# A change to a kernel

A Trainium2 kernel in Tile. Each change is traced through the code before it is run; then its result is given, and at the end why.

## The inputs

From the reference program:

~~~python
D_MODEL = 1024
BATCH = 1
SEQ = 1024
DEPTH = 1
HEAD_DIM = 64
D_MIX = 2 * D_MODEL
A_HEADS = D_MIX // 4 // HEAD_DIM
A_WIDTH = A_HEADS * HEAD_DIM
A_PATTERNS = ((128, 1), (512, 4), (2048, 16))
B_WIDTH = D_MIX // 2
B_HEADS = B_WIDTH // HEAD_DIM
B_GROUPS = 2
B_STATE = 128
B_CONV = 4
B_CHUNK = 128
C_HEADS = D_MIX // 4 // HEAD_DIM
C_KV_HEADS = 2
C_REP = C_HEADS // C_KV_HEADS
C_WIDTH = C_HEADS * HEAD_DIM
C_KV_WIDTH = C_KV_HEADS * HEAD_DIM
C_WINDOW = 128
BAND_BLOCK = 128
NORM_EPS = 1e-6
A_COLS = 4 * A_WIDTH
B_CONV_CH = B_WIDTH + 2 * B_GROUPS * B_STATE
B_COLS = B_WIDTH + B_CONV_CH + B_HEADS
C_COLS = 2 * C_WIDTH + 2 * C_KV_WIDTH
IN_COLS = A_COLS + B_COLS + C_COLS
kernel_name = "hymba_dilated_ssd_sinkswa_trunk"
_drawn_inputs = setup_inputs
def setup_inputs(seed: int = 0) -> dict:
    key = jax.random.key(seed)
    ks = jax.random.split(key, 16)
    f32 = jnp.float32
    x = jax.random.normal(ks[0], (BATCH, SEQ, D_MODEL), f32)
    c = jax.random.normal(ks[1], (BATCH, D_MODEL), f32)
    ada_w = jax.random.normal(ks[2], (DEPTH, D_MODEL, 3 * D_MODEL), f32) * (0.5 * D_MODEL ** -0.5)
    ada_b = jax.random.normal(ks[3], (DEPTH, 3 * D_MODEL), f32) * 0.02
    pre_norm_w = 1.0 + 0.02 * jax.random.normal(ks[4], (DEPTH, D_MODEL), f32)
    post_norm_w = 1.0 + 0.02 * jax.random.normal(ks[5], (DEPTH, D_MODEL), f32)
    w_in = jax.random.normal(ks[6], (DEPTH, D_MODEL, IN_COLS), f32) * D_MODEL ** -0.5
    conv_w = jax.random.normal(ks[7], (DEPTH, B_CONV, B_CONV_CH), f32) * B_CONV ** -0.5
    conv_b = 0.02 * jax.random.normal(ks[8], (DEPTH, B_CONV_CH), f32)
    dt0 = jnp.exp(jax.random.uniform(ks[9], (DEPTH, B_HEADS), f32,
                                     math.log(1e-3), math.log(1e-1)))
    dt_bias = dt0 + jnp.log(-jnp.expm1(-dt0))
    a_log = jnp.log(jax.random.uniform(ks[10], (DEPTH, B_HEADS), f32, 1.0, 16.0))
    d_skip = 1.0 + 0.02 * jax.random.normal(ks[11], (DEPTH, B_HEADS), f32)
    ssm_norm_w = 1.0 + 0.02 * jax.random.normal(ks[12], (DEPTH, B_WIDTH), f32)
    sinks = 0.5 * jax.random.normal(ks[13], (DEPTH, C_HEADS), f32)
    w_out = jax.random.normal(ks[14], (DEPTH, D_MIX, D_MODEL), f32) * D_MIX ** -0.5
    return {"x": x, "c": c, "ada_w": ada_w, "ada_b": ada_b, "pre_norm_w": pre_norm_w,
            "post_norm_w": post_norm_w, "w_in": w_in, "conv_w": conv_w, "conv_b": conv_b,
            "dt_bias": dt_bias, "a_log": a_log, "d_skip": d_skip, "ssm_norm_w": ssm_norm_w,
            "sinks": sinks, "w_out": w_out}
def setup_inputs(seed=0):
    import zlib
    import numpy as np
    out = dict(_drawn_inputs(seed))
    spreads = {}
    factors = {'pre_norm_w': 6.903,
     'post_norm_w': 22.452,
     'conv_b': 64.0,
     'd_skip': 200.0,
     'ssm_norm_w': 200.0,
     'sinks': 200.0}
    for name, (base, spread) in spreads.items():
        noise = np.random.default_rng([zlib.crc32(name.encode()), seed]).standard_normal(out[name].shape)
        drawn = base * np.exp(spread * noise) if base else spread * noise
        out[name] = __import__('jax').numpy.asarray(drawn.astype(out[name].dtype))
    for name, factor in factors.items():
        out[name] = (out[name] * factor).astype(out[name].dtype)
    return out
~~~

## The kernel

This version passes the check below. Parts that the changes do not touch are left out, as marked.

~~~python
import math
from contextlib import ExitStack
import numpy as np
import concourse.bass as bass
import concourse.tile as tile
from concourse import bacc, bass_isa, mybir
from concourse.bass_utils import run_bass_kernel_spmd
from concourse.masks import make_identity
from concourse._compat import with_exitstack
F32 = mybir.dt.float32
F32R = mybir.dt.float32r
AF = mybir.ActivationFunctionType
ALU = mybir.AluOpType
PSUM = bass.MemoryType.PSUM
DRAM = bass.MemoryType.DRAM
P = 128
SEQ = 1024
DM = 1024
NT = SEQ // P
KT = DM // P
IN_COLS = 5904
QA, KA, VA, ZA = 0, 512, 1024, 1536
ZB, XS, BB, CB, DT = 2048, 3072, 4096, 4352, 4608
# ... lines 24 to 45 stand in the diff
    return ap.bitcast(F32)
@with_exitstack
def trunk_kernel(ctx: ExitStack, tc, x, c, ada_w, ada_b, pre_w, post_w, w_in, conv_w, conv_b,
                 dt_bias, a_log, d_skip, ssm_w, sinks, w_out, consts, out):
    nc = tc.nc
    pe, act, dve, pool = nc.tensor, nc.scalar, nc.vector, nc.gpsimd
    const = ctx.enter_context(tc.tile_pool(name="const", bufs=1))
    dram = ctx.enter_context(tc.tile_pool(name="dram", bufs=1, space=DRAM))
    pp = ctx.enter_context(tc.tile_pool(name="pp", bufs=4, space=PSUM))
    pa = ctx.enter_context(tc.tile_pool(name="pa", bufs=2, space=PSUM))
    def bank(tag="s"):
        if tag == "pp":
            t = pp.tile([P, 512], F32, tag="pp", name="pp")
        else:
            t = pa.tile([P, 512], F32, tag=tag, name="pa_" + tag)
        return t
    ident = const.tile([P, P], F32, name="ident")
    make_identity(nc, ident)
    ones = const.tile([P, P], F32, name="ones")
    dve.memset(ones, 1.0)
    zeros = const.tile([P, P], F32, name="zeros")
    dve.memset(zeros, 0.0)
# ... lines 68 to 75 stand in the diff
    h_lo = [hpool.tile([P, SEQ], F32R, name=f"h_lo{i}") for i in range(KT)]
    wpool_cm = tc.tile_pool(name="wpool", bufs=2)
    wpool = wpool_cm.__enter__()
    w_in_v = w_in[0].rearrange("(kt p) n -> p kt n", p=P)
    def load_w(col0, n):
        raw = wpool.tile([P, KT, P], F32, tag="w_raw", name="w_raw")
        hi = wpool.tile([P, KT, P], F32R, tag="w_hi", name="w_hi", bufs=3)
        lo = wpool.tile([P, KT, P], F32R, tag="w_lo", name="w_lo", bufs=3)
        nc.sync.dma_start(raw[:, :, :n], w_in_v[:, :, col0:col0 + n])
        act.copy(hi[:, :, :n], raw[:, :, :n])
        dve.tensor_tensor(lo[:, :, :n], raw[:, :, :n], f32(hi[:, :, :n]), op=ALU.subtract)
        return hi, lo
    def proj_step(ps, hi, lo, kt):
        for i, (w, h) in enumerate(((hi, h_hi), (hi, h_lo), (lo, h_hi))):
            for b in range(2):
                pe.matmul(ps[b], w[:, kt, :], h[kt][:, b * 512:(b + 1) * 512],
                          start=(kt == 0 and i == 0), stop=(kt == KT - 1 and i == 2))
    def proj_t(col0):
        hi, lo = load_w(col0, P)
        ps = [bank("pp"), bank("pp")]
# ... lines 96 to 102 stand in the diff
            raw = wpool.tile([P, 3, 328], F32, tag="w_raw", name="wn_raw")
            o = 0
            for c0, m in pieces:
                nc.sync.dma_start(raw[:, :nk, o:o + m], w_in_v[:, k0:k0 + nk, c0:c0 + m])
                o += m
            hi = wpool.tile([P, 3, 328], F32R, tag="w_hi", name="wn_hi", bufs=3)
            act.copy(hi[:, :nk], raw[:, :nk])
            lo = wpool.tile([P, 3, 328], F32R, tag="w_lo", name="wn_lo", bufs=3)
            dve.tensor_tensor(lo[:, :nk], raw[:, :nk], f32(hi[:, :nk]), op=ALU.subtract)
            tiles.append((hi, lo))
        for tt in range(NT):
            ps = bank("pp")
            ts_ = slice(tt * P, (tt + 1) * P)
# ... lines 116 to 128 stand in the diff
    st = st_cm.__enter__()
    rows1 = st.tile([40, P], F32, name="rows1")
    nc.scalar.dma_start(rows1[0:8, :], c.rearrange("o (t p) -> (o t) p", p=P))
    nc.scalar.dma_start(rows1[8:16, :], pre_w.rearrange("o (t p) -> (o t) p", p=P))
    nc.scalar.dma_start(rows1[16:40, :], ada_b.rearrange("o (t p) -> (o t) p", p=P))
    x_v = x[0].rearrange("(tt p) d -> p tt d", p=P)
    x_sb = st.tile([P, NT, DM], F32, name="x_sb")
    for tt in range(NT):
        nc.sync.dma_start(x_sb[:, tt, :], x_v[:, tt, :])
    ps_c = bank()
    pe.transpose(ps_c[:, :40], rows1, ident[:40, :40])
    cols1 = const.tile([P, 40], F32, name="cols1")
    act.copy(cols1, ps_c[:, :40])
    c_th = st.tile([P, 8], F32, name="c_th")
    act.activation(c_th, cols1[:, 0:8], AF.Tanh, scale=0.5)
    dve.tensor_scalar(c_th, c_th, 1.0, 0.5, op0=ALU.add, op1=ALU.mult)
    c_act = const.tile([P, 8], F32, name="c_act")
# ... lines 146 to 148 left out
    scale_b1 = const.tile([P, 8], F32, name="scale_b1")
    dve.tensor_scalar(scale_b1, cols1[:, 24:32], 1.0, None, op0=ALU.add)
    ssq = st.tile([P, NT], F32, name="ssq")
    rstd = st.tile([P, NT], F32, name="rstd")
    for tt in range(NT):
        sq_junk = st.tile([P, DM], F32, tag="sq_junk", name="sq_junk")
        act.activation(sq_junk, x_sb[:, tt, :], AF.Square, accum_out=ssq[:, tt:tt + 1])
        pool.tensor_scalar(rstd[:, tt:tt + 1], ssq[:, tt:tt + 1], 1.0 / DM, EPS, op0=ALU.mult, op1=ALU.add)
        pool.tensor_tensor(rstd[:, tt:tt + 1], rstd[:, tt:tt + 1], mhalf, op=ALU.pow)
        dve.tensor_scalar(x_sb[:, tt, :], x_sb[:, tt, :], rstd[:, tt:tt + 1], None, op0=ALU.mult)
    ada_v = ada_w[0].rearrange("(kt p) n -> p kt n", p=P)
    first_w = [load_w(BB, P), load_w(CB, P)]
    first_ps = [[bank("pp"), bank("pp")] for _ in range(2)]
    for j in range(KT):
# ... lines 163 to 165 left out
        acc = st.tile([P, 2 * P], F32, tag="ada_acc", name="ada_acc", bufs=2)
        dve.tensor_scalar(acc, ada_t[:, 0], c_act[:, 0:1], None, op0=ALU.mult)
# ... lines 168 to 176 left out
        for b in range(2):
            ps_t = bank()
            for i in range(4):
                pe.transpose(ps_t[:, i * P:(i + 1) * P], x_sb[:, b * 4 + i, j * P:(j + 1) * P], ident)
            hs = slice(b * 512, (b + 1) * 512)
            act.activation(h_hi[j][:, hs], ps_t, AF.Identity, bias=sc[:, 0:1], scale=sc[:, 1:2])
            h_f = st.tile([P, 512], F32, tag="h_f", name="h_f", bufs=2)
            dve.tensor_scalar(h_f, ps_t, sc[:, 1:2], sc[:, 0:1], op0=ALU.mult, op1=ALU.add)
            dve.tensor_tensor(h_lo[j][:, hs], h_f, f32(h_hi[j][:, hs]), op=ALU.subtract)
        for (hi, lo), ps in zip(first_w, first_ps):
            proj_step(ps, hi, lo, j)
    st_cm.__exit__(None, None, None)
    bp_cm = tc.tile_pool(name="bpool", bufs=2)
    bp = bp_cm.__enter__()
    rows2 = bp.tile([68, P], F32, name="rows2", tag="rows2", bufs=1)
# ... lines 192 to 194 left out
    dsk = bp.tile([8, 2], F32, name="dsk", tag="dsk", bufs=1)
    nc.scalar.dma_start(dsk, d_skip.rearrange("o (t h) -> (o t) h", h=2))
    rows3 = bp.tile([8, P], F32, name="rows3", tag="rows3", bufs=1)
    dve.tensor_scalar(rows3.rearrange("t (h p) -> t h p", h=2), fap(dsk, 0, [[1, 2], [0, 64]]), 0.5, None,
                      op0=ALU.mult)
    ps_c = bank()
    pe.transpose(ps_c[:, 0:68], rows2, ident[:68, :68])
    pe.transpose(ps_c[:, 128:136], rows3, ident[:8, :8])
    cols2 = const.tile([P, 68], F32, name="cols2")
    act.copy(cols2, ps_c[:, 0:68])
    d_c = const.tile([P, 8], F32, name="d_c")
    act.copy(d_c, ps_c[:, 128:136])
    ssm_c = const.tile([P, 8], F32, name="ssm_c")
    dve.tensor_scalar(ssm_c, cols2[:, 60:68], 0.5, None, op0=ALU.mult)
    dtb = const.tile([P, 16], F32, name="dtb")
    nc.scalar.dma_start(dtb, row_bcast(dt_bias, 16))
    aneg = const.tile([P, 16], F32, name="aneg")
    nc.scalar.dma_start(aneg, row_bcast(a_log, 16))
    act.activation(aneg, aneg, AF.Exp)
    dve.tensor_scalar(aneg, aneg, -1.0, None, op0=ALU.mult)
    eps_c = const.tile([P, 1], F32, name="eps_c")
# ... lines 216 to 222 stand in the diff
            act.copy(raw[:, 3 + b * 512:3 + (b + 1) * 512], ps[b])
            act.activation(acc[:, hs], ps[b], AF.Identity, bias=cols2[:, 48 + ct:49 + ct],
                           scale=cols2[:, 36 + ct:37 + ct])
        for k in (2, 1, 0):
            dve.scalar_tensor_tensor(acc, raw[:, k:k + SEQ], cols2[:, 12 * k + ct:12 * k + ct + 1], acc,
                                     op0=ALU.mult, op1=ALU.add)
        th = raw[:, 3:3 + SEQ]
        act.activation(th, acc, AF.Tanh, scale=0.5)
        dve.scalar_tensor_tensor(dst, th, 1.0, acc, op0=ALU.add, op1=ALU.mult)
    def gate_tile(pool_, tag, bufs, col0):
        ps = proj_t(col0)
        g = pool_.tile([P, SEQ], F32, tag=tag, name=tag, bufs=bufs)
        for b in range(2):
            hs = slice(b * 512, (b + 1) * 512)
            act.activation(g[:, hs], ps[b], AF.Tanh, scale=0.5)
            dve.scalar_tensor_tensor(g[:, hs], g[:, hs], 1.0, ps[b], op0=ALU.add, op1=ALU.mult)
        return g
    def conv_group(g, first=None):
        bt = bp.tile([P, SEQ], F32, tag="bc", name="bt", bufs=3)
        conv_tile(first[0] if first else proj_t(BB + g * P), 8 + g, bt)
        ct = bp.tile([P, SEQ], F32, tag="bc", name="ct", bufs=3)
        conv_tile(first[1] if first else proj_t(CB + g * P), 10 + g, ct)
        xs = []
        for i in range(4):
            xt = bp.tile([P, SEQ], F32, tag="xs", name="xs", bufs=5)
            conv_tile(proj_t(XS + (4 * g + i) * P), 4 * g + i, xt)
            xs.append(xt)
# ... lines 250 to 258 stand in the diff
    dve.tensor_tensor(dt, dt, fap(dtb, 0, [[0, NT], [1, 16]]), op=ALU.add)
    sp_u = small("sp_u")
    dve.scalar_tensor_tensor(sp_u, dt, -1.0, dt, op0=ALU.mult, op1=ALU.max)
    act.activation(sp_u, sp_u, AF.Exp, scale=-1.0)
    sp_z = small("sp_z")
    dve.tensor_scalar(sp_z, sp_u, 2.0, None, op0=ALU.add)
    dve.reciprocal(sp_z, sp_z)
# ... lines 266 to 268 left out
    dve.tensor_scalar(sp_u, sp_q, 2.0 / 15.0, 2.0 / 13.0, op0=ALU.mult, op1=ALU.add)
    for n in (11, 9, 7, 5, 3, 1):
        dve.tensor_tensor(sp_u, sp_u, sp_q, op=ALU.mult)
        dve.tensor_scalar(sp_u, sp_u, 2.0 / n, None, op0=ALU.add)
    dve.tensor_tensor(sp_u, sp_u, sp_z, op=ALU.mult)
    dve.scalar_tensor_tensor(dt, dt, 0.0, sp_u, op0=ALU.max, op1=ALU.add)
    dta = small("dta")
    dve.tensor_tensor(dta, dt, fap(aneg, 0, [[0, NT], [1, 16]]), op=ALU.mult)
    dta_f = dta.rearrange("p t h -> p (t h)")
    acum = const.tile([P, NT, 16], F32, name="acum")
    acum_f = acum.rearrange("p t h -> p (t h)")
    ps_a = bank()
    pe.matmul(ps_a[:, 0:P], tri, dta_f, start=True, stop=True)
    act.copy(acum_f, ps_a[:, 0:P])
    ps_a2 = bank("o")
    pe.matmul(ps_a2[:, 0:P], ones, dta_f, start=True, stop=True)
    cd = const.tile([P, NT, 16], F32, name="cd")
    act.activation(cd.rearrange("p t h -> p (t h)"), ps_a2[:, 0:P], AF.Exp)
    dte = const.tile([P, NT, 16], F32, name="dte")
    dte_f = dte.rearrange("p t h -> p (t h)")
    dve.tensor_tensor(dte_f, ps_a2[:, 0:P], acum_f, op=ALU.subtract)
    act.activation(dte_f, dte_f, AF.Exp)
    dve.tensor_scalar(dt, dt, 0.125, None, op0=ALU.mult)
# ... lines 292 to 300 stand in the diff
        bn = bp.tile([P, NT, P], F32, tag="bn", name="bn", bufs=1)
        for b in range(2):
            ps = bank()
            for i in range(4):
                pe.transpose(ps[:, i * P:(i + 1) * P], bt[:, (4 * b + i) * P:(4 * b + i + 1) * P], ident)
            act.copy(bn[:, 4 * b:4 * b + 4, :].rearrange("p t n -> p (t n)"), ps)
        h = bp.tile([P, 512], F32, tag="h", name="h", bufs=1)
        for ch in range(NT):
            cs = slice(ch * P, (ch + 1) * P)
            ab = bp.tile([P, 8, P], F32, tag="ab", name="ab", bufs=3)
            nc.sync.dma_start(ab.rearrange("p h l -> p (h l)"),
                              bass.AP(tensor=at_dram.tensor, offset=at_dram[ch * 16 + h0:ch * 16 + h0 + 1, :].offset,
                                      ap=[[0, P], [1, 8 * P]]))
            if ch:
# ... lines 315 to 328 stand in the diff
            ps_x8 = ps_x.rearrange("p (h d) -> p h d", h=8)
            xdt = bp.tile([P, 8, 64], F32, tag="xdt", name="xdt")
            dve.tensor_tensor(xdt, ps_x8, fap(dt, ch * 16 + h0, [[1, 8], [0, 64]]), op=ALU.mult)
            if ch < NT - 1:
                xde = bp.tile([P, 8, 64], F32, tag="xde", name="xde")
                dve.tensor_tensor(xde, ps_x8, fap(dte, ch * 16 + h0, [[1, 8], [0, 64]]), op=ALU.mult)
            ps_d = bank()
            for i in range(4):
                for r in range(2):
                    pe.matmul(ps_d[64 * r:64 * r + 64, i * P:(i + 1) * P], xdt[:, 2 * i + r, :], ab[:, 2 * i + r, :],
                              start=True, stop=True)
            if ch:
# ... lines 341 to 352 stand in the diff
                if ch == 0:
                    dve.tensor_copy(h, ps_s)
                else:
                    h8 = h.rearrange("p (h d) -> p h d", h=8)
                    dve.tensor_tensor(h8, h8, fap(cd, ch * 16 + h0, [[1, 8], [0, 64]]), op=ALU.mult)
                    dve.tensor_tensor(h, h, ps_s, op=ALU.add)
# ... lines 359 to 381 stand in the diff
    ssd_group(1, *grp1)
    finish_group(1, grp1[2])
# ... lines 384 to 414 stand in the diff
            hs = slice(b * 512, (b + 1) * 512)
            act.copy(q[d:d + 64, hs], ps[b][r:r + 64, :])
            dve.tensor_tensor(q[64 - d:128 - d, hs], ps[b][r:r + 64, :], f32(q[d:d + 64, hs]), op=ALU.subtract)
# ... lines 418 to 568 stand in the diff
    op = ctx.enter_context(tc.tile_pool(name="opool", bufs=2))
    gpw = op.tile([P, DM], F32, tag="gpw", name="gpw", bufs=1)
    gacc = op.tile([P, DM], F32, tag="gacc", name="gacc", bufs=1)
    for k in range(KT):
# ... lines 573 to 576 left out
        else:
            dve.scalar_tensor_tensor(gacc, g_t, c_act[:, k:k + 1], gacc, op0=ALU.mult, op1=ALU.add)
    gb = op.tile([P, DM], F32, tag="g_t", name="gb")
    nc.scalar.dma_start(gb, bass.AP(tensor=ada_b.tensor, offset=ada_b[0:1, 2 * DM:].offset, ap=[[0, P], [1, DM]]))
    for b in range(2):
        hs = slice(b * 512, (b + 1) * 512)
        ps = bank()
        pe.matmul(ps, ones, gacc[:, hs], start=True, stop=True)
        dve.tensor_tensor(gpw[:, hs], ps, gb[:, hs], op=ALU.add)
    pw = op.tile([P, DM], F32, tag="g_t", name="pw")
    nc.scalar.dma_start(pw, row_bcast(post_w, DM))
# ... lines 588 to 590 left out
    for kt in order:
        raw = op.tile([P, DM], F32, tag="wo_raw", name="wo_raw")
        nc.sync.dma_start(raw, w_out[0][kt * P:(kt + 1) * P, :])
        hi = op.tile([P, DM], F32R, name=f"wo_hi{kt}", bufs=1)
        act.copy(hi, raw)
        lo = op.tile([P, DM], F32R, name=f"wo_lo{kt}", bufs=1)
        dve.tensor_tensor(lo, raw, f32(hi), op=ALU.subtract)
        wo[kt] = (hi, lo)
    def finish_rows(tt, ps):
        ysb = op.tile([P, DM], F32, tag="ysb", name="ysb")
        xr = op.tile([P, DM], F32, tag="xr", name="xr")
        nc.scalar.dma_start(xr, x_v[:, tt, :])
        sq = op.tile([P, 2], F32, tag="sq", name="sq")
        for b in range(2):
            hs = slice(b * 512, (b + 1) * 512)
            act.activation(ysb[:, hs], ps[b], AF.Square, accum_out=sq[:, b:b + 1])
            dve.tensor_tensor(ysb[:, hs], ps[b], gpw[:, hs], op=ALU.mult)
        rs = op.tile([P, 1], F32, tag="rs", name="rs")
        pool.tensor_tensor(rs, sq[:, 0:1], sq[:, 1:2], op=ALU.add)
        pool.tensor_scalar(rs, rs, 1.0 / DM, EPS, op0=ALU.mult, op1=ALU.add)
# ... lines 611 to 625 stand in the diff
                    hs = slice(b * 512, (b + 1) * 512)
                    for m, (s_, w_) in enumerate(((yh, hi), (yh, lo), (yl, hi))):
                        pe.matmul(pss[i][b], s_[:, i * P:(i + 1) * P], w_[:, hs],
                                  start=(n == 0 and m == 0), stop=(n == 15 and m == 2))
        for i in range(2):
            finish_rows(t0 + i, pss[i])
def kernel(x, c, ada_w, ada_b, pre_norm_w, post_norm_w, w_in, conv_w, conv_b, dt_bias, a_log, d_skip,
           ssm_norm_w, sinks, w_out):
    arrays = {"x": x, "c": c, "ada_w": ada_w, "ada_b": ada_b, "pre_norm_w": pre_norm_w, "post_norm_w": post_norm_w,
              "w_in": w_in, "conv_w": conv_w, "conv_b": conv_b, "dt_bias": dt_bias, "a_log": a_log,
              "d_skip": d_skip, "ssm_norm_w": ssm_norm_w, "sinks": sinks, "w_out": w_out,
              "consts": shape_constants()}
    arrays = {n: np.ascontiguousarray(a) for n, a in arrays.items()}
# ... lines 639 to 645 left out
~~~

## The check

Each version is built for the chip and then run in the instruction-level simulator with its race detector on. The run must end, and the outputs must be finite and agree with the reference within bounds. A version can fail by a data race, a semaphore race, a deadlock, NaN or inf, wrong values, a read of memory that it has not written, or a refusal by the build. The simulator fills memory that was never written with NaN and refuses most reads of bytes that still belong to an earlier tile. Tile gives a tile its slot at its first write; tiles of one tag take their slots in the order in which the code first writes them, while other ready work may be reordered; a deadlock over slots is found when the kernel is built.

## Change 1, to the kernel above

~~~diff
--- before.py
+++ after.py
@@ -24,22 +24,16 @@
 QC, ZC, KC, VC = 4624, 5136, 5648, 5776
 NEG = -1.0e30
 EPS = 1e-6
-MASKA_W = 1152
-MASKC_W = 256
-CONST_W = MASKA_W + MASKC_W + P
+BLK = 192
+NEAR_W, CLS_W = 256, 384
 def shape_constants():
     p = np.arange(P)[:, None]
-    d = np.arange(MASKA_W)[None, :] - P - p
-    mult = (
-        ((d >= 0) & (d <= 128)).astype(np.int64)
-        + ((d >= 0) & (d <= 512) & (d % 4 == 0))
-        + ((d >= 0) & (d <= 2048) & (d % 16 == 0))
-    )
-    mask_a = np.where(mult > 0, 8.0 * np.log(np.maximum(mult, 1)), NEG)
-    dc = np.arange(MASKC_W)[None, :] - p
-    mask_c = np.where((dc >= 0) & (dc <= 128), 0.0, NEG)
-    tri = (p <= np.arange(P)[None, :]).astype(np.float64)
-    return np.concatenate([mask_a, mask_c, tri], axis=1).astype(np.float32)
+    d = np.arange(NEAR_W)[None, :] - p
+    near = np.where((d >= 0) & (d <= 128), 0.0, NEG)
+    mult = ((d >= 0) & (d <= 128)).astype(np.int64) + ((d >= 0) & (d <= 512) & (d % 4 == 0))
+    cls = np.where(mult > 0, 8.0 * np.log(np.maximum(mult, 1)), NEG)
+    tri = np.where(d[:, :P] >= 0, 1.0, 0.0)
+    return np.concatenate([near, cls[:, :P], cls, tri], axis=1).astype(np.float32)
 def fap(ap, off, dims):
     return bass.AP(tensor=ap.tensor, offset=ap.offset + off, ap=[list(ap.ap[0])] + [list(d) for d in dims])
 def f32(ap):
@@ -68,8 +62,16 @@
     mhalf = const.tile([P, 1], F32, name="mhalf")
     dve.memset(mhalf, -0.5)
     tri = const.tile([P, P], F32, name="tri")
-    nc.scalar.dma_start(tri, consts[:, MASKA_W + MASKC_W:])
+    nc.scalar.dma_start(tri, consts[:, NEAR_W + CLS_W:])
     y_dram = [dram.tile([P, SEQ], F32, name=f"y_dram{i}") for i in range(16)]
+    z_dram = [dram.tile([P, SEQ], F32, name=f"z_dram{i}") for i in range(8)]
+    v_dram = dram.tile([SEQ, 6 * BLK], F32, name="v_dram")
+    l_dram = [dram.tile([2, SEQ], F32, name=f"l_dram{i}") for i in range(8)]
+    m_dram = [dram.tile([2, SEQ], F32, name=f"m_dram{i}") for i in range(4)]
+    r_dram = [dram.tile([2, SEQ], F32, name=f"r_dram{i}") for i in range(8)]
+    ss_dram = [dram.tile([1, SEQ], F32, name=f"ss_dram{i}") for i in range(2)]
+    rs_dram = [dram.tile([1, SEQ], F32, name=f"rs_dram{i}") for i in range(2)]
+    at_dram = dram.tile([P, P], F32, name="at_dram")
     hpool_cm = tc.tile_pool(name="hpool", bufs=1)
     hpool = hpool_cm.__enter__()
     h_hi = [hpool.tile([P, SEQ], F32R, name=f"h_hi{i}") for i in range(KT)]
@@ -96,7 +98,7 @@
         for kt in range(KT):
             proj_step(ps, hi, lo, kt)
         return ps
-    def proj_n(pieces, n, voff, dt_n):
+    def proj_n(pieces, n, evac):
         tiles = []
         for k0 in range(0, KT, 3):
             nk = min(3, KT - k0)
@@ -116,13 +118,9 @@
             for kt in range(KT):
                 hi, lo = tiles[kt // 3]
                 for i, (h, w) in enumerate(((h_hi, hi), (h_hi, lo), (h_lo, hi))):
-                    pe.matmul(ps[:, :n], h[kt][:, ts_], w[:, kt % 3, :],
+                    pe.matmul(ps[:, :n], h[kt][:, ts_], w[:, kt % 3, :n],
                               start=(kt == 0 and i == 0), stop=(kt == KT - 1 and i == 2))
-            if dt_n:
-                dve.tensor_copy(dt[:, tt, :], ps[:, :dt_n])
-            vst = wpool.tile([P, 328], F32, tag="vst", name="vst", bufs=1)
-            act.copy(vst[:, :n - dt_n], ps[:, dt_n:n])
-            nc.sync.dma_start(v_dram[tt * P:(tt + 1) * P, voff:voff + n - dt_n], vst[:, :n - dt_n])
+            evac(tt, ps)
     def row_bcast(ap, n):
         return bass.AP(tensor=ap.tensor, offset=ap.offset, ap=[[0, P], [1, n]])
     st_cm = tc.tile_pool(name="startup", bufs=1)
@@ -216,7 +214,7 @@
     dve.memset(eps_c, EPS)
     def conv_tile(ps, ct, dst):
         raw = bp.tile([P, SEQ + 4], F32, tag="conv_raw", name="conv_raw")
-        acc = bp.tile([P, SEQ], F32, tag="conv_acc", name="conv_acc")
+        acc = dst
         pool.memset(raw[:, 0:3], 0.0)
         for b in range(2):
             hs = slice(b * 512, (b + 1) * 512)
@@ -250,9 +248,16 @@
         return bt, ct, xs
     grp0 = conv_group(0, first_ps)
     dt = const.tile([P, NT, 16], F32, name="dt")
-    v_dram = dram.tile([SEQ, 640], F32, name="v_dram")
-    proj_n([(DT, 16), (VC, P), (VA, 184)], 328, 0, 16)
-    proj_n([(VA + 184, 328)], 328, 312, 0)
+    v_st1 = bp.tile([P, 632], F32, tag="v_st1", name="v_st1", bufs=1)
+    pool.memset(v_st1, 1.0)
+    def evac_n1(tt, ps):
+        dve.tensor_copy(dt[:, tt, :], ps[:, 0:16])
+        act.copy(fap(v_st1, 0, [[BLK, 2], [1, 64]]), fap(ps, 16, [[64, 2], [1, 64]]))
+        act.copy(fap(v_st1, P, [[BLK, 2], [1, 64]]), fap(ps, 16, [[64, 2], [1, 64]]))
+        act.copy(fap(v_st1, 2 * BLK, [[P, 2], [1, 64]]), fap(ps, 144, [[64, 2], [1, 64]]))
+        act.copy(v_st1[:, 3 * BLK:3 * BLK + 56], ps[:, 272:328])
+        nc.sync.dma_start(v_dram[tt * P:(tt + 1) * P, 0:632], v_st1)
+    proj_n([(DT, 16), (VC, P), (VA, 184)], 328, evac_n1)
     def small(name):
         t = bp.tile([P, NT, 16], F32, name=name, tag="sm_" + name, bufs=1)
         return t
@@ -292,9 +297,10 @@
     dve.tensor_tensor(dte, dte, dt, op=ALU.mult)
     ps_a3 = bank()
     pe.transpose(ps_a3[:, 0:P], acum_f, ident)
+    nacum = const.tile([P, NT, 16], F32, name="nacum")
+    dve.tensor_scalar(nacum, acum, -1.0, None, op0=ALU.mult)
     acum_t = bp.tile([P, P], F32, tag="acum_t", name="acum_t", bufs=1)
     act.copy(acum_t, ps_a3[:, 0:P])
-    at_dram = dram.tile([P, P], F32, name="at_dram")
     nc.sync.dma_start(at_dram, acum_t)
     def ssd_group(g, bt, ct, xs):
         h0 = 8 * g
@@ -315,14 +321,13 @@
                 e = bp.tile([P, 4, P], F32, tag="e", name="e")
                 for r in range(2):
                     act.activation(e[64 * r:64 * r + 64], fap(ab[64 * r:64 * r + 64], r * P, [[2 * P, 4], [1, P]]), AF.Exp)
-            dve.tensor_tensor(ab, ab, fap(acum, ch * 16 + h0, [[1, 8], [0, P]]), op=ALU.subtract)
-            dve.tensor_scalar(ab, ab, 0.0, None, op0=ALU.min)
-            act.activation(ab, ab, AF.Exp)
+            for i in range(8):
+                act.activation(ab[:, i, :], ab[:, i, :], AF.Exp, bias=nacum[:, ch, h0 + i:h0 + i + 1])
             ps_g = bank()
             pe.matmul(ps_g[:, 0:P], bt[:, cs], ct[:, cs], start=True, stop=True)
             gm = bp.tile([P, P], F32, tag="gm", name="gm")
             dve.tensor_tensor(gm, ps_g[:, 0:P], tri, op=ALU.mult)
-            dve.tensor_tensor(ab, ab, fap(gm, 0, [[0, 8], [1, P]]), op=ALU.mult)
+            dve.scalar_tensor_tensor(ab, ab, 1.0, fap(gm, 0, [[0, 8], [1, P]]), op0=ALU.min, op1=ALU.mult)
             ps_x = bank("o")
             for i in range(4):
                 pe.transpose(ps_x[:, i * P:(i + 1) * P], xs[i][:, cs], ident)
@@ -341,12 +346,12 @@
                 ps_o = bank("o")
                 for i in range(4):
                     pe.matmul(ps_o[:, i * P:(i + 1) * P], h[:, i * P:(i + 1) * P], ct[:, cs], start=True, stop=True)
-                dve.tensor_tensor(e.rearrange("p h l -> p (h l)"), ps_o, e.rearrange("p h l -> p (h l)"), op=ALU.mult)
+                e_f = e.rearrange("p h l -> p (h l)")
+                dve.tensor_tensor(e_f, ps_o, e_f, op=ALU.mult)
+                dve.tensor_tensor(e_f, ps_d, e_f, op=ALU.add)
             for i in range(4):
                 dve.scalar_tensor_tensor(xs[i][:, cs], xs[i][:, cs], d_c[:, 4 * g + i:4 * g + i + 1],
-                                         ps_d[:, i * P:(i + 1) * P], op0=ALU.mult, op1=ALU.add)
-                if ch:
-                    dve.tensor_tensor(xs[i][:, cs], xs[i][:, cs], e[:, i, :], op=ALU.add)
+                                         e[:, i, :] if ch else ps_d[:, i * P:(i + 1) * P], op0=ALU.mult, op1=ALU.add)
             if ch < NT - 1:
                 ps_s = bank()
                 pe.matmul(ps_s, bn[:, ch, :], xde.rearrange("p h d -> p (h d)"), start=True, stop=True)
@@ -359,23 +364,26 @@
     def finish_group(g, xs):
         ssum = bp.tile([P, SEQ], F32, tag="ssum", name="ssum", bufs=1)
         for i in range(4):
-            z2 = gate_tile(bp, "z2", 3, ZB + (4 * g + i) * P)
+            z2 = gate_tile(bp, "z2", 2, ZB + (4 * g + i) * P)
             dve.tensor_tensor(xs[i], xs[i], z2, op=ALU.mult)
             if i == 0:
                 act.activation(ssum, xs[i], AF.Square)
             else:
                 act.activation(z2, xs[i], AF.Square)
-                dve.tensor_tensor(ssum, ssum, z2, op=ALU.add)
-        rs = bp.tile([P, SEQ], F32, tag="z2", name="rs", bufs=3)
+                pool.tensor_tensor(ssum, ssum, z2, op=ALU.add)
+            nc.sync.dma_start(y_dram[4 + 4 * g + i], xs[i])
+        sr = bp.tile([1, SEQ], F32, tag="sr", name="sr", bufs=1)
         for b in range(2):
             hs = slice(b * 512, (b + 1) * 512)
             ps = bank()
-            pe.matmul(ps, ones, ssum[:, hs], start=True, stop=True)
-            act.activation(rs[:, hs], ps, AF.Sqrt, bias=eps_c, scale=1.0 / (4 * 512))
-            dve.reciprocal(rs[:, hs], rs[:, hs])
-        for i in range(4):
-            dve.scalar_tensor_tensor(xs[i], xs[i], ssm_c[:, 4 * g + i:4 * g + i + 1], rs, op0=ALU.mult, op1=ALU.mult)
-            nc.sync.dma_start(y_dram[4 + 4 * g + i], xs[i])
+            pe.matmul(ps[0:1, :], ones[:, 0:1], ssum[:, hs], start=True, stop=True)
+            act.copy(sr[:, hs], ps[0:1, :])
+        nc.sync.dma_start(ss_dram[g], sr)
+        st8 = const.tile([P, 8], F32, name=f"st8_{g}")
+        nc.sync.dma_start(st8, ss_dram[g].rearrange("o (p j) -> (o p) j", j=8))
+        dve.tensor_scalar(st8, st8, 1.0 / (4 * 512), EPS, op0=ALU.mult, op1=ALU.add)
+        pool.tensor_tensor(st8, st8, fap(mhalf, 0, [[0, 8]]), op=ALU.pow)
+        nc.sync.dma_start(rs_dram[g].rearrange("o (p j) -> (o p) j", j=8), st8)
     ssd_group(0, *grp0)
     finish_group(0, grp0[2])
     grp1 = conv_group(1)
@@ -384,31 +392,37 @@
     bp_cm.__exit__(None, None, None)
     ap_cm = tc.tile_pool(name="apool", bufs=2)
     ap = ap_cm.__enter__()
-    mask_a = ap.tile([P, MASKA_W], F32, tag="mask_a", name="mask_a", bufs=1)
-    nc.sync.dma_start(mask_a, consts[:, 0:MASKA_W])
-    mask_c = ap.tile([P, MASKC_W], F32, tag="mask_c", name="mask_c", bufs=1)
-    nc.sync.dma_start(mask_c, consts[:, MASKA_W:MASKA_W + MASKC_W])
-    sink_b = ap.tile([P, 8], F32, tag="sink_b", name="sink_b", bufs=1)
+    masks = ap.tile([P, NEAR_W + CLS_W], F32, tag="masks", name="masks", bufs=1)
+    nc.sync.dma_start(masks, consts[:, 0:NEAR_W + CLS_W])
+    sink_b = const.tile([P, 8], F32, name="sink_b")
     nc.scalar.dma_start(sink_b, row_bcast(sinks, 8))
-    sink8 = ap.tile([P, 8], F32, tag="sink8", name="sink8", bufs=1)
+    sink8 = const.tile([P, 8], F32, name="sink8")
     dve.tensor_scalar(sink8, sink_b, 8.0, None, op0=ALU.mult)
-    v_v = v_dram.rearrange("(tt p) n -> p tt n", p=P)
-    def v_tile(cols, dup):
-        w = 64 if dup else P
-        vh = ap.tile([P, NT, 192], F32R, tag="v_hi", name="v_hi")
-        vl = ap.tile([P, NT, 192], F32R, tag="v_lo", name="v_lo")
-        dve.tensor_copy(vh[:, :, 64:128], fap(ones, 0, [[0, NT], [1, 64]]))
-        dve.tensor_copy(vl[:, :, 64:128], fap(zeros, 0, [[0, NT], [1, 64]]))
-        for b in range(2):
-            bs = slice(4 * b, 4 * b + 4)
-            stg = ap.tile([P, 4, w], F32, tag="v_st", name="v_st", bufs=1)
-            nc.sync.dma_start(stg, v_v[:, bs, cols:cols + w])
-            for r in range(2):
-                o = 128 * r
-                src = stg if dup else stg[:, :, 64 * r:64 * r + 64]
-                act.copy(vh[:, bs, o:o + 64], src)
-                dve.tensor_tensor(vl[:, bs, o:o + 64], src, f32(vh[:, bs, o:o + 64]), op=ALU.subtract)
-        return vh, vl
+    k_lo = []
+    for d in (0, 64):
+        kl = ap.tile([P, SEQ], F32R, tag=f"k_lo{d}", name=f"k_lo{d}", bufs=1)
+        for i in range(8):
+            dve.tensor_copy(kl[64 - d:128 - d, i * P:(i + 1) * P], zeros[64 - d:128 - d, :])
+        k_lo.append(kl)
+    v_st2 = ap.tile([P, 520], F32, tag="v_st2", name="v_st2", bufs=1)
+    pool.memset(v_st2, 1.0)
+    def evac_n2(tt, ps):
+        act.copy(v_st2[:, 0:8], ps[:, 0:8])
+        act.copy(v_st2[:, 72:136], ps[:, 8:72])
+        for i in range(2):
+            act.copy(fap(v_st2, 136 + BLK * i, [[P, 2], [1, 64]]), fap(ps, 72 + P * i, [[64, 2], [1, 64]]))
+        nc.sync.dma_start(v_dram[tt * P:(tt + 1) * P, 632:1152], v_st2)
+    proj_n([(VA + 184, 328)], 328, evac_n2)
+    def v_near(blk):
+        v = ap.tile([P, NT, BLK], F32, tag="v", name="v_near", bufs=3)
+        nc.sync.dma_start(v, v_dram.rearrange("(tt p) n -> p tt n", p=P)[:, :, blk * BLK:(blk + 1) * BLK])
+        return v
+    def v_class(blk):
+        v = ap.tile([P, NT, BLK], F32, tag="v", name="v_class", bufs=3)
+        src = v_dram.rearrange("(kb p r) n -> p kb r n", p=P, r=4)
+        for kb in range(2):
+            nc.sync.dma_start(v[:, 4 * kb:4 * kb + 4, :], src[:, kb, :, blk * BLK:(blk + 1) * BLK])
+        return v
     def q_stack(ps, r, d):
         q = ap.tile([P, SEQ], F32R, tag="q_st", name="q_st", bufs=3)
         for b in range(2):
@@ -418,151 +432,138 @@
         return q
     def k_stacks(ps, d):
         kh = ap.tile([P, SEQ], F32R, tag="k_hi", name="k_hi")
-        kl = ap.tile([P, SEQ], F32R, tag="k_lo", name="k_lo")
-        o = 64 - d
-        for i in range(8):
-            pool.tensor_copy(kl[o:o + 64, i * P:(i + 1) * P], zeros[o:o + 64, :])
+        kl = k_lo[d // 64]
         for b in range(2):
             hs = slice(b * 512, (b + 1) * 512)
             act.copy(kh[d:d + 64, hs], ps[b][d:d + 64, :])
-            act.copy(kh[o:o + 64, hs], ps[b][d:d + 64, :])
+            act.copy(kh[64 - d:128 - d, hs], ps[b][d:d + 64, :])
             dve.tensor_tensor(kl[d:d + 64, hs], ps[b][d:d + 64, :], f32(kh[d:d + 64, hs]), op=ALU.subtract)
         return kh, kl
-    def split_p(t, sizes):
-        res = []
-        ends = np.cumsum(sizes)
-        for m, e_ in zip(sizes, ends):
-            o = int(e_) - m
-            ph = ap.tile([P, 512], F32R, tag="p_hi", name="p_hi", bufs=3)
-            act.copy(ph[:, :m], t[:, o:o + m])
-            pl = ap.tile([P, 512], F32R, tag="p_lo", name="p_lo", bufs=3)
-            dve.tensor_tensor(pl[:, :m], t[:, o:o + m], f32(ph[:, :m]), op=ALU.subtract)
-            res.append((ph, pl))
-        return res
-    def pv(dst, vh, vl, kb, r, ph, pl, start, stop):
-        lo_v = vl[:, kb, 64:192] if r else vl[:, kb, 0:64]
-        lo_d = dst if r else dst[0:64]
-        st_ = vh[:, kb, 64 * r:64 * r + 128]
-        pe.matmul(dst, st_, ph, start=start, stop=False, skip_group_check=True)
-        pe.matmul(dst, st_, pl, start=False, stop=False, skip_group_check=True)
-        pe.matmul(lo_d, lo_v, ph, start=False, stop=stop, skip_group_check=True)
-    def scores(dst, kh, kl, kb, q, qs):
-        ks = slice(kb * P, (kb + 1) * P)
-        pe.matmul(dst, kh[:, ks], q[:, qs], start=True, stop=False)
-        pe.matmul(dst, kl[:, ks], q[:, qs], start=False, stop=True)
-    def head_c(head, q, kh, kl, vh, vl, y):
-        r = head % 2
-        t = ap.tile([P, 2 * SEQ], F32, tag="t", name="t")
+    def attn_head(r, q, ks, vn, vc, o_dst, l_dst, sink=None, m_dst=None):
+        kh, kl = ks
+        t = ap.tile([P, 27 * P], F32, tag="t", name="t")
+        co = 15 * P
+        def scores(dst, k_ap, q_ap):
+            for i, k in enumerate((kh, kl)):
+                pe.matmul(dst, k_ap(k), q_ap, start=(i == 0), stop=(i == 1))
         for kp in range(4):
             ps = bank()
             for i in range(2):
                 kb = 2 * kp + i
                 n = P if kb == 7 else 256
-                scores(ps[:, 256 * i:256 * i + n], kh, kl, kb, q, slice(kb * P, kb * P + n))
+                scores(ps[:, 256 * i:256 * i + n], lambda k: k[:, kb * P:(kb + 1) * P], q[:, kb * P:kb * P + n])
             if kp < 3:
-                dve.tensor_tensor(t[:, 512 * kp:512 * kp + 512], ps, fap(mask_c, 0, [[0, 2], [1, 256]]), op=ALU.add)
+                dve.tensor_tensor(t[:, 512 * kp:512 * kp + 512], ps, fap(masks, 0, [[0, 2], [1, 256]]), op=ALU.add)
             else:
-                dve.tensor_tensor(t[:, 1536:1792], ps[:, 0:256], mask_c, op=ALU.add)
-                dve.tensor_tensor(t[:, 1792:1920], ps[:, 256:384], mask_c[:, 0:P], op=ALU.add)
-        for b in range(2):
+                dve.tensor_tensor(t[:, 1536:1792], ps[:, 0:256], masks[:, 0:256], op=ALU.add)
+                dve.tensor_tensor(t[:, 1792:1920], ps[:, 256:384], masks[:, 0:P], op=ALU.add)
+        if vc is not None:
+            for c_ in range(4):
+                ps = bank()
+                q_ap = fap(q, c_, [[4, 256]])
+                for kb in range(2):
+                    scores(ps[:, 256 - 256 * kb:512 - 256 * kb], lambda k: fap(k, 512 * kb + c_, [[4, P]]), q_ap)
+                dve.tensor_tensor(t[:, co + CLS_W * c_:co + CLS_W * (c_ + 1)], ps[:, P:512],
+                                  masks[:, NEAR_W:NEAR_W + CLS_W], op=ALU.add)
+        for b in range(2):
+            hs = slice(512 * b, 512 * b + 512)
             mx = ap.tile([P, 512], F32, tag="mx", name="mx")
             mb = ap.tile([P, 512], F32, tag="mb", name="mb")
-            j0 = 4 * b
-            if b == 0:
-                dve.tensor_copy(mx[:, 0:P], t[:, 0:P])
-                dve.tensor_tensor(mx[:, P:512], fap(t, P, [[256, 3], [1, P]]), fap(t, 256, [[256, 3], [1, P]]), op=ALU.max)
+            near0 = 7 * P * b
+            n_near = 3 + b
+            prev, diag = (fap(t, P + 768 * b + P * i, [[256, n_near], [1, P]]) for i in range(2))
+            mxn = mx if b else mx[:, P:512]
+            if sink is not None:
+                dve.scalar_tensor_tensor(mxn, prev, sink8[:, sink:sink + 1], diag, op0=ALU.max, op1=ALU.max)
             else:
-                dve.tensor_tensor(mx, fap(t, 7 * P, [[256, 4], [1, P]]), fap(t, 8 * P, [[256, 4], [1, P]]), op=ALU.max)
+                dve.tensor_tensor(mxn, prev, diag, op=ALU.max)
+            if vc is None:
+                if b == 0:
+                    dve.tensor_scalar(mx[:, 0:P], t[:, 0:P], sink8[:, sink:sink + 1], None, op0=ALU.max)
+            else:
+                if b == 0:
+                    early = fap(t, co + P, [[1, P], [CLS_W, 4]])
+                    dve.tensor_tensor(mx[:, P:512], mx[:, P:512], fap(t, co + P + 32, [[1, 96], [CLS_W, 4]]), op=ALU.max)
+                    dve.tensor_tensor(mx[:, 0:P], t[:, 0:P], fap(t, co + P, [[1, 32], [CLS_W, 4]]), op=ALU.max)
+                else:
+                    dve.tensor_tensor(mx, mx, fap(t, co, [[1, P], [CLS_W, 4]]), op=ALU.max)
+                    dve.tensor_tensor(mx, mx, fap(t, co + 256, [[1, P], [CLS_W, 4]]), op=ALU.max)
             pool.partition_all_reduce(mb, mx, P, bass_isa.ReduceOp.max)
-            dve.tensor_scalar(mb, mb, sink8[:, head:head + 1], None, op0=ALU.max)
-            act.activation(mx, mb, AF.Exp, bias=sink_b[:, head:head + 1], scale=-0.125)
             if b == 0:
                 dve.tensor_tensor(t[:, 0:P], t[:, 0:P], mb[:, 0:P], op=ALU.subtract)
-                tv, mv = fap(t, P, [[256, 3], [P, 2], [1, P]]), fap(mb, P, [[P, 3], [0, 2], [1, P]])
-                lo, hi = 0, 7 * P
+            tv = fap(t, P + 768 * b, [[256, n_near], [P, 2], [1, P]])
+            dve.tensor_tensor(tv, tv, fap(mb, 0 if b else P, [[P, n_near], [0, 2], [1, P]]), op=ALU.subtract)
+            nv = t[:, near0:near0 + (8 if b else 7) * P]
+            act.activation(nv, nv, AF.Exp, scale=0.125)
+            if vc is not None:
+                if b == 0:
+                    tv = fap(t, co + P, [[CLS_W, 4], [1, P]])
+                    mv = fap(mb, 0, [[1, 4], [4, P]])
+                else:
+                    tv = fap(t, co, [[CLS_W, 4], [256, 2], [1, P]])
+                    mv = fap(mb, 0, [[1, 4], [0, 2], [4, P]])
+                dve.tensor_tensor(tv, tv, mv, op=ALU.subtract)
+                act.activation(tv, tv, AF.Exp, scale=0.125)
+            o_ps = bank("o")
+            vs = slice(64 * r, 64 * r + 128)
+            mm = []
+            if b == 0:
+                near = [(0, 0, 2), (1, 2, 2), (2, 4, 2), (3, 6, 1)]
             else:
-                tv, mv = fap(t, 7 * P, [[256, 4], [P, 2], [1, P]]), fap(mb, 0, [[P, 4], [0, 2], [1, P]])
-                lo, hi = 7 * P, 15 * P
-            dve.tensor_tensor(tv, tv, mv, op=ALU.subtract)
-            act.activation(t[:, lo:hi], t[:, lo:hi], AF.Exp, scale=0.125)
-            o_ps = bank("o")
-            if b == 0:
-                sizes = [512, 384]
-                mm = [(0, 0, 2, 0, 0), (1, 1, 2, 0, 2), (2, 2, 2, 1, 0), (3, 3, 1, 1, 2)]
-            else:
-                sizes = [384, 512, 128]
-                mm = [(3, 0, 1, 0, 0), (4, 0, 2, 0, 1), (5, 1, 2, 1, 0), (6, 2, 2, 1, 2), (7, 3, 1, 2, 0)]
-            pieces = split_p(t[:, lo:hi], sizes)
-            for i, (kb, col, n, pc, off) in enumerate(mm):
-                ph, pl = (a[:, off * P:(off + n) * P] for a in pieces[pc])
-                pv(o_ps[:, col * P:(col + n) * P], vh, vl, kb, r, ph, pl, i == 0, i == len(mm) - 1)
-            hs = slice(512 * b, 512 * b + 512)
-            rv, rl = slice(64 * r, 64 * r + 64), slice(64 - 64 * r, 128 - 64 * r)
-            dve.tensor_tensor(mx[rv], o_ps[rl], mx[rv], op=ALU.add)
-            dve.tensor_scalar(mx[rv], mx[rv], 2.0, None, op0=ALU.mult)
-            dve.reciprocal(mx[rv], mx[rv])
-            dve.tensor_tensor(y[rv, hs], y[rv, hs], mx[rv], op=ALU.mult)
-            dve.tensor_tensor(y[rv, hs], y[rv, hs], o_ps[rv], op=ALU.mult)
-    def head_a(qt, q, kh, kl, vh, vl, r):
-        nb = 2 * qt + 2
-        qs = slice(qt * 256, qt * 256 + 256)
-        t = ap.tile([P, 2 * SEQ], F32, tag="t", name="t")
-        for kp in range(nb // 2):
-            ps = bank()
-            for i in range(2):
-                scores(ps[:, 256 * i:256 * i + 256], kh, kl, 2 * kp + 1 - i, q, qs)
-            x0 = 256 * qt - P * (2 * kp + 1) + P
-            dve.tensor_tensor(t[:, 512 * kp:512 * kp + 512], ps, fap(mask_a, x0, [[P, 2], [1, 256]]), op=ALU.add)
-        n = nb * 256
-        mx = ap.tile([P, 512], F32, tag="mx", name="mxa")
-        mb = ap.tile([P, 256], F32, tag="mb", name="mba")
-        w = 512 if qt else 256
-        dve.tensor_tensor(mx[:, 0:w], t[:, 0:w], t[:, w:2 * w], op=ALU.max)
-        for o in range(2 * w, n, w):
-            dve.tensor_tensor(mx, mx, t[:, o:o + w], op=ALU.max)
-        if qt:
-            dve.tensor_tensor(mx[:, 0:256], mx[:, 0:256], mx[:, 256:512], op=ALU.max)
-        pool.partition_all_reduce(mb, mx[:, 0:256], P, bass_isa.ReduceOp.max)
-        tv = t[:, 0:n].rearrange("p (b q) -> p b q", q=256)
-        dve.tensor_tensor(tv, tv, fap(mb, 0, [[0, nb], [1, 256]]), op=ALU.subtract)
-        act.activation(t[:, 0:n], t[:, 0:n], AF.Exp, scale=0.125)
-        o_ps = bank("o")
-        for kp, (ph, pl) in enumerate(split_p(t, [512] * (n // 512))):
-            for i in range(2):
-                pv(o_ps[:, 0:256], vh, vl, 2 * kp + 1 - i, r, ph[:, 256 * i:256 * i + 256], pl[:, 256 * i:256 * i + 256],
-                   kp == 0 and i == 0, kp == nb // 2 - 1 and i == 1)
-        return o_ps
+                near = [(3, 7, 1), (4, 8, 2), (5, 10, 2), (6, 12, 2), (7, 14, 1)]
+            for kb, blk, n in near:
+                col = max(kb - 4 * b, 0)
+                mm.append((o_ps[:, col * P:(col + n) * P], vn[:, kb, vs], t[:, blk * P:(blk + n) * P]))
+            if vc is not None:
+                for c_ in range(4):
+                    for kb in range(1 + b):
+                        off = co + CLS_W * c_ + (P + P * b if kb == 0 else 0)
+                        mm.append((fap(o_ps, c_, [[4, P]]), vc[:, 4 * kb + c_, vs], t[:, off:off + P]))
+            for i, (dst, st_, mv) in enumerate(mm):
+                pe.matmul(dst, st_, mv, start=(i == 0), stop=(i == len(mm) - 1), skip_group_check=True)
+            osb = ap.tile([P, 512], F32, tag="osb", name="osb")
+            act.copy(osb, o_ps)
+            nc.sync.dma_start(o_dst[64 * r:64 * r + 64, hs], osb[64 * r:64 * r + 64])
+            nc.sync.dma_start(l_dst[r:r + 1, hs], osb[64 - 64 * r:65 - 64 * r])
+            if m_dst is not None:
+                nc.sync.dma_start(m_dst[r:r + 1, hs], mb[0:1])
+    def rows8(d):
+        return d.rearrange("h (p j) -> p h j", j=8)
+    def denominators(pr, sink=None):
+        lr = ap.tile([P, 2, 8], F32, tag="lr", name="lr")
+        nc.sync.dma_start(lr, rows8(l_dram[pr]))
+        if sink is not None:
+            mr = ap.tile([P, 2, 8], F32, tag="mr", name="mr")
+            nc.sync.dma_start(mr, rows8(m_dram[pr - 4]))
+            dve.scalar_tensor_tensor(mr, mr, -0.125, fap(sink_b, sink, [[1, 2], [0, 8]]), op0=ALU.mult, op1=ALU.add)
+            act.activation(mr, mr, AF.Exp)
+            dve.tensor_tensor(lr, lr, mr, op=ALU.add)
+        dve.tensor_scalar(lr, lr, 2.0, None, op0=ALU.mult)
+        dve.reciprocal(lr, lr)
+        nc.sync.dma_start(rows8(r_dram[pr]), lr)
     ps_k = proj_t(KC)
     k_c = [k_stacks(ps_k, 0), k_stacks(ps_k, 64)]
     for pr in range(4):
         kv = pr // 2
         if pr % 2 == 0:
-            v_c = v_tile(64 * kv, True)
-        y = gate_tile(ap, "y", 2, ZC + pr * P)
+            v_c = v_near(kv)
         ps_q = proj_t(QC + pr * P)
         for r in range(2):
             q = q_stack(ps_q, 64 * r, 64 * kv)
-            head_c(2 * pr + r, q, *k_c[kv], *v_c, y)
-        nc.sync.dma_start(y_dram[12 + pr], y)
+            attn_head(r, q, k_c[kv], v_c, None, y_dram[12 + pr], l_dram[4 + pr], sink=2 * pr + r, m_dst=m_dram[pr])
+        denominators(4 + pr, sink=2 * pr)
     for pr in range(4):
-        v_a = v_tile(P + pr * P, False)
+        vn, vc = v_near(2 + pr), v_class(2 + pr)
         ps_k = proj_t(KA + pr * P)
         ks = [k_stacks(ps_k, 0), k_stacks(ps_k, 64)]
         ps_q = proj_t(QA + pr * P)
-        qq = [q_stack(ps_q, 0, 0), q_stack(ps_q, 64, 64)]
-        y = gate_tile(ap, "y", 2, ZA + pr * P)
-        for qt in range(4):
-            hs = slice(qt * 256, qt * 256 + 256)
-            o_e = head_a(qt, qq[0], *ks[0], *v_a, 0)
-            rr = ap.tile([P, 256], F32, tag="rr", name="rr", bufs=1)
-            act.mul(rr[0:64], o_e[64:128, 0:256], 2.0)
-            o_o = head_a(qt, qq[1], *ks[1], *v_a, 1)
-            act.mul(rr[64:128], o_o[0:64, 0:256], 2.0)
-            dve.reciprocal(rr, rr)
-            dve.tensor_tensor(y[:, hs], y[:, hs], rr, op=ALU.mult)
-            dve.tensor_tensor(y[0:64, hs], y[0:64, hs], o_e[0:64, 0:256], op=ALU.mult)
-            dve.tensor_tensor(y[64:128, hs], y[64:128, hs], o_o[64:128, 0:256], op=ALU.mult)
-        nc.sync.dma_start(y_dram[pr], y)
+        for r in range(2):
+            q = q_stack(ps_q, 64 * r, 64 * r)
+            attn_head(r, q, ks[r], vn, vc, y_dram[pr], l_dram[pr])
+        denominators(pr)
+    for pr in range(8):
+        g = gate_tile(ap, "z_st", 2, (ZA + pr * P) if pr < 4 else (ZC + (pr - 4) * P))
+        nc.sync.dma_start(z_dram[pr], g)
     ap_cm.__exit__(None, None, None)
     wpool_cm.__exit__(None, None, None)
     hpool_cm.__exit__(None, None, None)
@@ -611,15 +612,36 @@
         pool.tensor_tensor(rs, rs, mhalf, op=ALU.pow)
         dve.scalar_tensor_tensor(xr, ysb, rs, xr, op0=ALU.mult, op1=ALU.add)
         nc.sync.dma_start(out[0][tt * P:(tt + 1) * P, :], xr)
+    rsb = []
+    for g in range(2):
+        t = op.tile([P, SEQ], F32, name=f"rsb{g}", bufs=1)
+        nc.scalar.dma_start(t, row_bcast(rs_dram[g], SEQ))
+        rsb.append(t)
+    def branch_rows(kt, c0, n):
+        yr = op.tile([P, n], F32, tag="y_raw", name="y_raw", bufs=4)
+        nc.sync.dma_start(yr, y_dram[kt][:, c0:c0 + n])
+        if 4 <= kt < 12:
+            dve.scalar_tensor_tensor(yr, yr, ssm_c[:, kt - 4:kt - 3], rsb[(kt - 4) // 4][:, c0:c0 + n],
+                                     op0=ALU.mult, op1=ALU.mult)
+        else:
+            pr = kt if kt < 4 else kt - 8
+            zr = op.tile([P, n], F32, tag="z_raw", name="z_raw", bufs=3)
+            nc.sync.dma_start(zr, z_dram[pr][:, c0:c0 + n])
+            rr = op.tile([P, n], F32, tag="r_raw", name="r_raw", bufs=3)
+            for h_ in range(2):
+                src = r_dram[pr][h_:h_ + 1, c0:c0 + n]
+                nc.sync.dma_start(rr[64 * h_:64 * h_ + 64], bass.AP(tensor=src.tensor, offset=src.offset, ap=[[0, 64], [1, n]]))
+            dve.tensor_tensor(yr, yr, zr, op=ALU.mult)
+            dve.tensor_tensor(yr, yr, rr, op=ALU.mult)
+        yh = op.tile([P, n], F32R, tag="y_hi", name="y_hi", bufs=4)
+        act.copy(yh, yr)
+        yl = op.tile([P, n], F32R, tag="y_lo", name="y_lo", bufs=4)
+        dve.tensor_tensor(yl, yr, f32(yh), op=ALU.subtract)
+        return yh, yl
     for t0 in range(0, NT, 2):
         pss = [[bank("pp"), bank("pp")] if (t0 // 2) % 2 == 0 else [bank("s"), bank("o")] for _ in range(2)]
         for n, kt in enumerate(order):
-            yr = op.tile([P, 256], F32, tag="y_raw", name="y_raw", bufs=4)
-            nc.sync.dma_start(yr, y_dram[kt][:, t0 * P:(t0 + 2) * P])
-            yh = op.tile([P, 256], F32R, tag="y_hi", name="y_hi", bufs=4)
-            act.copy(yh, yr)
-            yl = op.tile([P, 256], F32R, tag="y_lo", name="y_lo", bufs=4)
-            dve.tensor_tensor(yl, yr, f32(yh), op=ALU.subtract)
+            yh, yl = branch_rows(kt, t0 * P, 256)
             hi, lo = wo[kt]
             for i in range(2):
                 for b in range(2):
~~~

### Trace

1. Hunks in order.
 - Constants: the layout becomes near 256 | cls[:, :128] | cls 256 | tri 128, 768 columns in all.
 - New DRAM tiles: `z_dram`, `v_dram` [1024, 1152], `l_dram`, `m_dram`, `r_dram`, `ss_dram`, `rs_dram`, `at_dram`.
 - `proj_n` takes an `evac` callback, and tag `vst` is gone.
 - `conv_tile` uses `acc = dst`, and tag `conv_acc` is gone.
 - `evac_n1` and `v_st1` (632 columns) are added.
 - `nacum` is added; in `ssd_group` the clamp moves after Exp, and `ps_d` is added into `e`.
 - `finish_group` stores unnormalised xs; the row statistic goes through DRAM; `z2` has 2 slots.
 - Attention: `masks`, a fixed `k_lo` pair, `v_st2`, tag `v` (3 slots), and `attn_head` for both kinds, with banks "s" and "o".
 - The output phase gains `rsb`, `z_raw`, `r_raw` and `branch_rows`.

2. Constants. `tri` reads `consts[:, NEAR_W + CLS_W:]`, columns 640 to 767, and `masks` reads 0 to 639. `d[:, :P] >= 0` is column minus partition, the same triangle as before. Names `MASKA_W`, `MASKC_W` and `CONST_W` vanish; no printed line still uses them. Lines 639 to 645 are left out.

3. V layout. Is every column of `v_dram` written, in the right block? Block width is 192: V, 64 ones, V. `evac_n1` puts KV heads at 0 and 192 and their copies at 128 and 320; A heads 0 and 1 go at 384 and 512; 56 columns of head 2 go at 576. That ends at 632. `evac_n2` writes local 0:8 (global 632:640, the rest of head 2), 72:136 (global 704:768, head 3), then 136, 264, 328 and 456 from ps 72, 136, 200 and 264, the last ending at 520 and 328. Ones at local 8:72 are global 640:704, the middle of block 3. 632 + 520 = 1152 = 6·192, so every column is covered, and `pool.memset(..., 1.0)` supplies the gaps.

4. `proj_n`. `w[:, kt % 3, :n]` with n = 328 is the whole width. Three tiles live in three slots of `w_hi` and `w_lo`. Each `evac` reads the bank before its slot turns over, by dependencies that Tile records.

5. `conv_tile` in place. `act.activation(acc[:, hs], ps[b], ...)` first-writes dst; three taps accumulate with the same start and element order; Tanh reads `acc` into `raw`; the last line reads `th` and `acc` and writes `dst`. Element-aligned in place, no shifted overlap. The xs tag has 5 slots, and group 1's convs come after `finish_group(0, ...)` in code, so their first writes wait only on earlier work.

6. SSD decay. `act.activation(ab[:, i, :], ..., AF.Exp, bias=nacum[:, ch, h0 + i:...])` forms exp(acum_l − acum_s). For l < s the exponent is positive. How large? Pre-norm weights are near 6.9, so dt's pre-activation has a spread near 7 and softplus averages near 3. With a from 1 to 16, 127 steps give hundreds to thousands, far above 88, so inf arises in the masked triangle. The next line is `op0=ALU.min` with 1.0, then a multiply by `gm`: min(inf, 1) = 1, and `gm` is zero there, so the product is 0 and not NaN. On the kept side the exponent is ≤ 0 up to rounding. Values are right; inf stands in `ab` for one instruction. Whether a check on intermediate values objects is not shown by the code, and this stays open.

7. `e` is read before `ab` is overwritten (the `act.activation(e[...])` lines come first). `ps_o * e`, then `ps_d + e`: each instruction has one PSUM input, as the Trainium skill's PSUM page requires of VectorE. For ch = 0, `ps_d` is used directly, and `e` is not touched.

8. `finish_group`. M = 1 matmul into `ps[0:1, :]`, ScalarE copy, DRAM, reload as [128, 8], times 1/2048 plus EPS, power −0.5. That equals the removed Sqrt and reciprocal. `ssm_c` and `rsb` are applied in `branch_rows` for kt 4 to 11: index kt − 4, group (kt − 4)//4. ok.

9. Near scores. Block 2kb is the diagonal, 2kb+1 the next query block. For b = 0, prev is at blocks 1, 3, 5 and diag at 2, 4, 6; for b = 1, 7, 9, 11, 13 and 8, 10, 12, 14. The subtraction covers blocks 0 plus 1 to 6, then 7 to 14. All 15 are written: kp = 3 writes 1536:1920 and the unwritten `ps` columns 384:512 are not read.

10. Class scores. For class c, kb = 0 goes to `ps[:, 256:512]`, kb = 1 to `ps[:, 0:256]`; columns 128:512 are copied, giving kb = 1 with queries 128 to 255, then kb = 0 with 0 to 255. The masks cls[:, :128] and cls fit both. The multiplicity adds the 4-step and 16-step patterns; near adds the first. The key slice `fap(k, 512 * kb + c_, [[4, P]])` ends at 512 + 3 + 508 = 1023.

11. Maximum and exponent. b = 0: columns 0 to 127 take class queries 0 to 31, and 128 to 511 take 32 to 127 (96·4 = 384). b = 1 takes offsets `co` and `co + 256`. The Exp passes touch columns 128:256 for b = 0, and 0:128 with 256:384 for b = 1, disjoint. Every query has its diagonal, so the maximum is finite and exponents ≤ 0.

12. PV accumulation. The first matmul has start, clearing the bank's bits on all four quadrants; later ones overwrite clear columns and add on set ones, as the Trainium skill's PSUM page states. Near b = 0 covers columns 0:256, 128:384, 256:512, 384:512; class matmuls write with stride 4, 128 columns, within 512. `vc[:, 4 * kb + c_]` holds rows 512kb + 4p + c, matching the keys. r = 0 gives V then ones, so the denominator is row 64; r = 1 reverses it, row 0. `osb[64 - 64 * r:65 - 64 * r]` agrees.

13. `k_lo` persists with one slot per half: its zero half is written once, and `k_stacks` rewrites only `[d:d+64]`. Reuse by later heads is an ordinary write after read on one tile, which Tile orders. For `v`, C uses blocks 0 and 1 and A needs two of three slots per pair; earlier ones release first. No slot cycle appears.

14. Sinks and denominators. `mr` = sink − m/8, Exp, plus l, times 2, reciprocal. The factor 2 matches the doubled gate. `z_dram` and `r_dram` index kt − 8 for kt 12 to 15, giving 4 to 7, the indices written.

15. Space, attention phase, KiB per partition: hpool 64, wpool 8 + 12 + 12 = 32, const about 6; apool: masks 2.5, k_lo 8, v_st2 2, v 18, q 12, k_hi 8, t 27, mx and mb 8, osb 4, gates 8, about 98. Total near 200 of 208. Output phase: wo 128, gpw, gacc and g_t 16, wo_raw, ysb and xr 24, y/z/r tiles 18, rsb 8, const 6: also near 200. Both fit. PSUM stays 4 + 2 + 2 banks.

16. Weighing. The indexing, layouts, DRAM round trips and slots all close. The riskiest new access is the strided PV matmul into one shared bank, closed by `start=(i == 0)` and the per-column bits. The one open fault is the inf that Exp certainly makes in `ab`'s masked triangle; `op0=ALU.min` removes it before any sum or output. Outputs come out finite and equal, so a pass is the forecast, with inf on the way as the main alternative.

Verdict before the run: it passes the check (chance of passing: 64 in 100).

### Result

The version produced NaN or inf.

~~~text
NonfiniteError: dt.float32@ab_1281_set:[[1024, 128], [1, 128]]_acted has 6270 nonfinite elements, 38.26904296875%
~~~

## Trying a fix

Step 6 found it: the `AF.Exp` with bias `nacum` overflows in one head's 128 by 128 slice of `ab`. Of 16384 elements 6270 are nonfinite, 38.269 percent, within its 8128 masked ones. The bound must precede Exp; `ALU.min` against `acum` keeps the fused bias.

~~~diff
--- before.py
+++ after.py
@@ -322,4 +322,5 @@
                 for r in range(2):
                     act.activation(e[64 * r:64 * r + 64], fap(ab[64 * r:64 * r + 64], r * P, [[2 * P, 4], [1, P]]), AF.Exp)
+            dve.tensor_tensor(ab, ab, fap(acum, ch * 16 + h0, [[1, 8], [0, P]]), op=ALU.min)
             for i in range(8):
                 act.activation(ab[:, i, :], ab[:, i, :], AF.Exp, bias=nacum[:, ch, h0 + i:h0 + i + 1])
~~~

After the minimum, `ab` plus `nacum` is at most zero, so Exp stays finite; kept entries change at most by rounding and masked ones still meet zero in `gm`. The new line follows the reads into `e`, in the operand form of the removed subtraction, and adds no tile. The version was already built, so space and slots are settled. The remaining risk is the attention and output code after this point: strided PV sums, DRAM round trips and values. Chance of passing: 82 in 100.

The patched version passed the check.

The run confirms that bounding `ab` by `acum` before Exp removes the reported inf and that this version passes; it was not run on a chip. The patch cures the overflow and keeps the bias form. It puts back one of the two VectorE passes over `ab` that the change had taken out ahead of Exp; for `ch` above 0 that pass waits for the ScalarE reads of `ab` that fill `e`. The later `op0=ALU.min` with 1.0 is now redundant up to rounding.

## Why change 1 failed

The deciding rule comes from the message: a nonfinite result of `act.activation` is an error where it is written, so a clamp after the producing instruction is too late. Before the change, `dve.tensor_scalar(ab, ab, 0.0, None, op0=ALU.min)` stood ahead of Exp and protected these lines. On a chip (not run) min(inf, 1) is 1 and the product with `gm`'s zero is 0, so likely only the checker objects.

The trace in hindsight. Step 6 found the inf, which step 16 calls certain, but step 6 ended with "Whether a check on intermediate values objects is not shown by the code". Step 16 discounted it because `ALU.min` removes it "before any sum or output". The assumption was that only outputs count. The check lists "NaN or inf" as a failure without limiting it to outputs, and the first kernel clamped ahead of Exp. Together these should have made NaN or inf the forecast.

A number in step 6 is also loose: softplus "averages near 3" leaves out `dt_bias`, which for dt0 between 1e-3 and 1e-1 lies roughly between −6.9 and −2.3. An average near 1 is closer. The conclusion stands: 127 steps at a rate of 1 to 16 can still exceed 88. Step 6 also calls the `ALU.min` line the next line; the `ps_g` matmul and the multiply into `gm` stand between it and the Exp. Step 1 lists `v_dram` and `at_dram` among new DRAM tiles, but both stood in the code before: the diff moves `at_dram`, and moves and widens `v_dram`. Step 7 says that `e` is read before `ab` is overwritten; the lines it quotes read `ab` and write `e`, and its conclusion about the order holds. The trace named no second fault, and the patched version showed none.

To carry over. When a change moves a clamp from before an Exp to after it, bound the exponent on masked elements too. If it can exceed about 88, this check rejects the inf where it is written, although a later min and a zero mask would erase it.
